# Gated delta-rule layer, shared key-value projections and forget-gated attention

A Trainium2 kernel in Tile, and a series of changes to it. Each change is traced through the code, then its result is given.

The kernel runs a gated delta-rule layer over four quarters of 512 positions, projects its output with `Wout` into `h_d`, and then builds keys, queries, values, gates and forget sums for an attention layer. `Shared.run` multiplies row blocks by column groups with seven products per group, each operand split into a high and a low float32r part so that three matmuls replace one. `prep` generators make the row parts of blocks 1 and 2 while the products of the previous block are issued, and `finish` puts delayed work such as `turn` into `pend`, which `tick` counts down. Pools with a fixed number of slots per tag hold the tiles. A tile takes its slot at its first write and gives it up after its last reader, and tracked reads and writes order the engines and the DMAs.

## The inputs

The reference program's inputs, by name, type and shape:

~~~text
x: float32 [1, 2048, 1024]
gdn_pre_norm: float32 [1, 1024]
gdn_w_in: float32 [1, 1024, 4112]
gdn_conv_w: float32 [1, 4, 3072]
gdn_a_log: float32 [1, 8]
gdn_dt_bias: float32 [1, 8]
gdn_o_norm: float32 [1, 128]
gdn_w_out: float32 [1, 1024, 1024]
gdn_post_norm: float32 [1, 1024]
kv_norm: float32 [1024]
kv_w: float32 [1024, 2056]
kv_forget_bias: float32 [8]
kv_k_norm: float32 [128]
fox_pre_norm: float32 [1, 1024]
fox_w_in: float32 [1, 1024, 2048]
fox_q_norm: float32 [1, 128]
fox_w_out: float32 [1, 1024, 1024]
fox_post_norm: float32 [1, 1024]
~~~

## The kernel

This version passes the check below. Parts that the changes do not touch are left out, as marked.

~~~python
import math
from contextlib import ExitStack
import concourse.bass as bass
import concourse.tile as tile
from concourse import mybir
from concourse.masks import make_identity
from concourse._compat import with_exitstack
F32 = mybir.dt.float32
F32R = mybir.dt.float32r
BF16 = mybir.dt.bfloat16
I32 = mybir.dt.int32
AF = mybir.ActivationFunctionType
ALU = mybir.AluOpType
PSUM = bass.MemoryType.PSUM
DRAM = bass.MemoryType.DRAM
P = 128
L = 2048
D = 1024
H = 8
KT = D // P
EPS = 1e-6
SCALE = P ** -0.5
NEG = -1e30
C_CONV = 0
C_PRE = 96
C_ON = 104
C_KVN = 105
C_FPN = 113
C_KN = 121
C_QN = 122
def f(ap):
    return ap.bitcast(F32)
class K:
    pass
def setup(k, ins):
    nc, cp = k.nc, k.cp
    k.ident = cp.tile([P, P], F32, name="ident")
    make_identity(nc, k.ident)
    k.ones = cp.tile([P, P], F32, name="ones")
    nc.gpsimd.memset(k.ones, 1.0)
    k.tri = cp.tile([P, P], F32, name="tri")
# ... lines 42 to 44 left out
    sb0 = sp.enter_context(k.tc.tile_pool(name="sb0", bufs=1, side="left"))
    low = sb0.tile([P, P], F32, name="low")
    nc.gpsimd.affine_select(out=low, in_=k.ones, pattern=[[-1, P]], compare_op=ALU.is_gt,
                            fill=0.0, base=0, channel_multiplier=1)
    k.lowr = cp.tile([P, P], F32R, name="lowr")
    nc.vector.tensor_copy(k.lowr, low)
    k.mhalf = cp.tile([P, 8], F32, name="mhalf")
    nc.gpsimd.memset(k.mhalf, -0.5)
    rows = sb0.tile([P, P], F32, name="rows")
# ... lines 54 to 61 left out
    k.cols = cp.tile([P, P], F32, name="cols")
    with k.tc.tile_pool(name="ps0", bufs=1, space=PSUM) as pp:
        pt = pp.tile([P, P], F32, name="pt0")
# ... lines 65 to 67 left out
    k.hon = cp.tile([P, 1], F32, name="hon")
    nc.vector.tensor_scalar(out=k.hon, in0=k.cols[:, C_ON:C_ON + 1], scalar1=0.5, scalar2=None, op0=ALU.mult)
    k.qns = cp.tile([P, 1], F32, name="qns")
    nc.vector.tensor_scalar(out=k.qns, in0=k.cols[:, C_QN:C_QN + 1], scalar1=SCALE, scalar2=None, op0=ALU.mult)
def softplus(k, pool, t, shape, nm):
    nc = k.nc
    def tl(s):
        return pool.tile(shape, F32, tag="sp_" + s, name=f"sp_{s}_{nm}")
# ... lines 76 to 95 left out
    return sp
def rsqrt(k, out, x, n):
    k.nc.gpsimd.tensor_tensor(out=out, in0=x, in1=k.mhalf[:, :n], op=ALU.pow)
def split(k, hi, lo, src, eng=None):
    i = k.nc.scalar.copy(hi, src)
    (eng or k.nc.vector).tensor_tensor(out=lo, in0=src, in1=f(hi), op=ALU.subtract)
    return i.ins
def mm3(nc, out, ah, al, bh, bl, start, stop):
    nc.tensor.matmul(out, ah, bh, start=start, stop=False)
    nc.tensor.matmul(out, ah, bl, start=False, stop=False)
    nc.tensor.matmul(out, al, bh, start=False, stop=stop)
def gdn(k, ins, oT_d, chain, proj_, after_proj, wg_d):
    nc, tc = k.nc, k.tc
    NQ, TB, CH = 4, 512, 4
    G = 2
    U = G * CH
    def pool(st, name, bufs, side, **kw):
        return st.enter_context(tc.tile_pool(name=name, bufs=bufs, side=side, **kw))
# ... lines 114 to 123 left out
    wab = p1.tile([P, KT, P], F32R, name="wab")
    wab_f = p1.tile([P, KT, 16], F32, name="wab_f")
    wz = p1.tile([P, P], F32, name="wab_z")
# ... lines 127 to 131 left out
    dtb = p1.tile([P, H], F32, name="dtb")
    nc.sync.dma_start(dtb, ins["gdn_dt_bias"].to_broadcast([P, H]))
    alog = p1.tile([P, H], F32, name="alog")
    nc.sync.dma_start(alog, ins["gdn_a_log"].to_broadcast([P, H]))
    negA = p1.tile([P, H], F32, name="negA")
    nc.scalar.activation(negA, alog, AF.Exp)
    nc.vector.tensor_scalar(out=negA, in0=negA, scalar1=-1.0, scalar2=None, op0=ALU.mult)
    halo = p1.tile([P, 24, 3], F32, name="halo")
    nc.gpsimd.memset(halo, 0.0)
    S = c1.tile([P, H, P], F32, name="S")
    nc.gpsimd.memset(S, 0.0)
    Tn = c1.tile([P, U, 64], F32, name="Tn")
    nc.gpsimd.memset(Tn, 0.0)
    NB = 4 * U
    NG = P // NB
    NS = 32 // NG
    unit = c1.tile([P, NS, 32], F32, name="unit")
    nc.gpsimd.memset(unit, 0.0)
    for cg in range(NG):
        un = unit[cg * NB:(cg + 1) * NB]
        nc.gpsimd.affine_select(out=un, in_=un, pattern=[[-NG, NS], [1, 32]], compare_op=ALU.not_equal,
                                fill=1.0, base=-cg, channel_multiplier=0)
    w_d = pool(chain, "gwd", 1, "left", space=DRAM).tile([32, 2, P, KT, P], F32, name="w_d")
    kept = []
    gained = [(i, kt) for i in range(4) for kt in range(KT)]
    count = [1]
    loaded = []
    def gain():
        count[0] += 1
        if count[0] % 3 == 1 and loaded:
            i, kt, wr, col = loaded.pop(0)
            nc.scalar.activation(wr, wr, AF.Copy, scale=k.cols[:, col + kt:col + kt + 1])
            nc.sync.dma_start(wg_d[i, kt], wr)
        if count[0] % 3 or not gained:
            return
        i, kt = gained.pop(0)
        wn, base, col = (("kv_w", 0, C_KVN), ("fox_w_in", 0, C_FPN), ("kv_w", D, C_KVN), ("fox_w_in", D, C_FPN))[i]
        w = ins[wn] if wn == "kv_w" else ins[wn][0]
        wr = p2.tile([P, D], F32, tag="x", bufs=4, name=f"wgr{i}_{kt}")
        nc.sync.dma_start(wr, w[kt * P:(kt + 1) * P, base:base + D])
        loaded.append((i, kt, wr, col))
    turns, first = [], {}
    def keep():
        ct, wh, wl = kept.pop(0)
        nc.sync.dma_start(w_d[ct, 0], f(wh))
        nc.sync.dma_start(w_d[ct, 1], f(wl))
    def bc(ap, n):
        return ap.unsqueeze(1).to_broadcast([ap.shape[0], n, ap.shape[-1]])
    def prep(qt):
        t0 = qt * TB
        q_ = f"q{qt}"
        xts = []
        xss = p2.tile([P, 4], F32, tag="xss", name=f"xss_{q_}")
        for tt in range(4):
            xt = p2.tile([P, D], F32, tag="x", bufs=4, name=f"x_{q_}_{tt}")
            with tc.high_priority() if qt == 0 else ExitStack():
                nc.sync.dma_start(xt, x[t0 + tt * P:t0 + (tt + 1) * P, :])
            junk = p1.tile([P, D], BF16, tag="junk", name=f"jx_{q_}_{tt}")
            nc.scalar.activation(junk, xt, AF.Square, accum_out=xss[:, tt:tt + 1])
            xts.append(xt)
        if qt == 0:
            for ct, pool_, tag, shape in ((H, c1, "Ai", [P, 32, 32]), (0, c2, "attn", [P, U, P])):
                wr = pool_.tile(shape, F32, tag=tag, name=f"wr0_{ct}").rearrange("p a b -> p (a b)")
                first[ct] = wr = wr.rearrange("p (t c) -> p t c", c=P)
                nc.sync.dma_start(wr, w_in[:, ct * P:(ct + 1) * P].rearrange("(t p) c -> p t c", p=P))
        xrs = p2.tile([P, 4], F32, tag="xrs", name=f"xrs_{q_}")
# ... lines 198 to 205 left out
        xh = [p1.tile([P, TB], F32R, tag="xh", bufs=10, name=f"xh_{q_}_{kt}") for kt in range(KT)]
        xl = [p1.tile([P, TB], F32R, tag="xl", bufs=10, name=f"xl_{q_}_{kt}") for kt in range(KT)]
        def turn(kt):
            pt = pm.tile([P, TB], F32, tag="tr", name=f"ptx_{q_}_{kt}")
            for tt in range(4):
                nc.tensor.transpose(out=pt[:, tt * P:(tt + 1) * P], in_=xts[tt][:, kt * P:(kt + 1) * P],
                                    identity=k.ident)
            g = k.cols[:, C_PRE + kt:C_PRE + kt + 1]
            nc.scalar.activation(xh[kt], pt, AF.Copy, scale=g)
            nc.vector.scalar_tensor_tensor(out=xl[kt], in0=pt, scalar=g, in1=f(xh[kt]),
                                           op0=ALU.mult, op1=ALU.subtract)
        def decay():
            pab = pq.tile([P, TB], F32, tag="kkq", name=f"pab_{q_}")
# ... lines 219 to 221 left out
            abT = p1.tile([32, TB], F32, tag="abT", name=f"abT_{q_}")
            nc.vector.tensor_copy(abT, pab[0:32, :])
            pab2 = pq.tile([P, CH, 32], F32, tag="kkq", name=f"pab2_{q_}")
            for c in range(CH):
                nc.tensor.transpose(out=pab2[:, c, :], in_=abT[:, c * P:(c + 1) * P], identity=k.ident[0:32, 0:32])
            ab2 = p1.tile([P, CH, 32], F32, tag="ab2", name=f"ab2_{q_}")
            nc.vector.tensor_copy(ab2, pab2)
            ta = p1.tile([P, CH, H], F32, tag="ta", name=f"ta_{q_}")
# ... lines 230 to 232 left out
            g = p2.tile([P, CH, H], F32, tag="g", name=f"g_{q_}")
            nc.vector.tensor_tensor(out=g, in0=sp, in1=bc(negA, CH), op=ALU.mult)
            beta = p2.tile([P, CH, H], F32, tag="beta", name=f"beta_{q_}")
# ... lines 236 to 239 left out
            gh = p2.tile([P, CH, H], F32R, tag="gh", name=f"gh_{q_}")
            nc.vector.tensor_copy(gh, g)
            gl = p2.tile([P, CH, H], F32R, tag="gl", name=f"gl_{q_}")
            nc.vector.tensor_tensor(out=gl, in0=g, in1=f(gh), op=ALU.subtract)
            pg = pq.tile([P, 2, CH * H], F32, tag="kkq", name=f"pg_{q_}")
# ... lines 245 to 247 left out
            gc = p1.tile([P, 3, CH, H], F32, tag="gc", name=f"gc_{q_}")
# ... lines 249 to 251 left out
            eg = c2.tile([P, 3, CH, H], F32, tag="eg", name=f"eg_{q_}")
            nc.scalar.activation(eg, gc, AF.Exp)
            neg = c2.tile([P, CH, H], F32, tag="neg", name=f"neg_{q_}")
# ... lines 255 to 264 left out
    def project(qt, hg, state, tiles):
# ... lines 266 to 269 left out
        At = c2.tile([P, U, P], F32, tag="At", name=f"At_{gn}")
        attn = c2.tile([P, U, P], F32, tag="attn", name=f"attn_{gn}")
        zT = c2.tile([P, G, TB], F32, tag="zT", name=f"zT_{gn}")
        rq = c2.tile([P, U], F32, tag="rq", name=f"rq_{gn}")
        brk2 = c2.tile([P, U], F32, tag="brk2", name=f"brk2_{gn}")
        def wsplit(col, nm):
            ct = col // P
            wh = p2.tile([P, KT, P], F32R, tag="wh", bufs=4, name=f"wh_{nm}")
            wl = p2.tile([P, KT, P], F32R, tag="wl", bufs=4, name=f"wl_{nm}")
# ... lines 279 to 285 left out
            else:
                wr = p2.tile([P, D], F32, tag="x", bufs=4, name=f"wr_{nm}").rearrange("p (t c) -> p t c", c=P)
# ... lines 288 to 295 left out
        def proj(col, nm):
            wh, wl = wsplit(col, nm)
            pp = pm.tile([P, TB], F32, tag="mm", name=f"pp_{nm}")
# ... lines 299 to 310 left out
        def decays(h, E):
            rg = p1.tile([P, 2, CH, P], F32R, tag="rg", name=f"rg_{q_}_{h}")
            for i, gg in enumerate(state[3:5]):
                nc.gpsimd.tensor_tensor(out=rg[:, i], in0=bc(k.tri, CH),
                                        in1=f(gg[:, :, h:h + 1]).to_broadcast([P, CH, P]), op=ALU.mult)
            pdf = pq.tile([P, CH, P], F32, tag="kkq", name=f"pdf_{q_}_{h}")
            for i in range(2):
                nc.tensor.matmul(pdf.rearrange("p a b -> p (a b)"), k.lowr,
                                 rg[:, i].rearrange("p a b -> p (a b)"), start=i == 0, stop=i == 1)
            nc.scalar.activation(E, pdf, AF.Exp)
            nc.gpsimd.affine_select(out=E, in_=E, pattern=[[0, CH], [1, P]], compare_op=ALU.is_ge,
                                    fill=0.0, base=0, channel_multiplier=-1)
        for hl in range(G):
            h = hg * G + hl
            us = slice(hl * CH, (hl + 1) * CH)
            kq = c2.tile([P, CH, 2, P], F32, tag="kq", bufs=4, name=f"kq_{q_}_{h}")
            vR = c2.tile([P, CH, P], F32, tag="vR", bufs=4, name=f"vR_{q_}_{h}")
            kd = c2.tile([P, CH, P], F32, tag="kd", bufs=4, name=f"kd_{q_}_{h}")
# ... lines 329 to 331 left out
            E = p2.tile([P, CH, P], F32, tag="E", name=f"E_{q_}_{h}")
# ... lines 333 to 336 left out
            ssn = p2.tile([P, 2, CH], F32, tag="ssn", name=f"ssn_{q_}_{h}")
            rn = p2.tile([P, 2, CH], F32, tag="rn", name=f"rn_{q_}_{h}")
            vs = p2.tile([P, CH], F32, tag="vs", name=f"vs_{q_}_{h}")
            for kind in (1, 0, 2):
# ... lines 341 to 346 left out
                def tail(h=h, hl=hl, us=us, kq=kq, vR=vR, kd=kd, E=E, ssn=ssn, rn=rn, vs=vs, kind=kind, ct=ct, nm=nm, pp=pp):
                    cx = p2.tile([P, TB + 3], F32, tag="cx", name=f"cx_{nm}")
# ... lines 349 to 352 left out
                    acc = p2.tile([P, TB], F32, tag="acc", name=f"acc_{nm}")
# ... lines 354 to 357 left out
                    th = p2.tile([P, TB], F32, tag="th", bufs=3, name=f"th_{nm}")
# ... lines 359 to 366 left out
                    def rest():
                        pt = pm.tile([P, CH, P], F32, tag="tr", name=f"pt_{nm}")
                        for c in range(CH):
                            nc.tensor.transpose(out=pt[:, c, :], in_=src[:, c, :], identity=k.ident)
                        if kind < 2:
                            for c in range(CH):
                                junk = p2.tile([P, P], BF16, tag="junk2", name=f"j_{nm}_{c}")
# ... lines 374 to 378 left out
                        if kind == 0:
# ... lines 380 to 388 left out
                            for cc in range(0, CH, 2):
                                pk = pq.tile([P, 2, 2, P], F32, tag="kkq", name=f"pk_{q_}_{h}_{cc}")
# ... lines 391 to 406 left out
        for hl in range(G):
# ... lines 408 to 411 left out
            th = p2.tile([P, TB], F32, tag="th", bufs=3, name=f"thz_{q_}_{h}")
# ... lines 413 to 416 left out
    def finish(qt, hg, state, tiles):
# ... lines 418 to 422 left out
        d1 = pd.tile([4, U, 32, 32], F32, tag="d1", name=f"d1_{gn}")
        d2 = pd.tile([4, U, 32, 32], F32, tag="d2", name=f"d2_{gn}")
        for b in range(4):
            nc.sync.dma_start(d1[b].rearrange("u s c -> s u c"), At[32 * b:32 * b + 32, :, 32 * b:32 * b + 32])
        Ai = c1.tile([P, 32, 32], F32, tag="Ai", name=f"Ai_{gn}")
        for cg in range(NG):
            nc.sync.dma_start(Ai[cg * NB:(cg + 1) * NB], d1.rearrange("b u s c -> (b u) s c"))
        Ti = c1.tile([P, NS, 32], F32, tag="Ti", name=f"Ti_{gn}")
        nc.vector.tensor_copy(Ti, unit)
        for j in range(31):
            n, w = j // NG + 1, 31 - j
            tmp = c1.tile([P, NS, 32], F32, tag="tmp", name=f"tmp_{gn}_{j}")
# ... lines 435 to 446 left out
        px = ps.tile([P, U, 32], F32, tag="sc", name=f"px_{gn}")
# ... lines 448 to 452 left out
        X1 = c1.tile([P, U, 32], F32, tag="X1", name=f"X1_{gn}")
# ... lines 454 to 456 left out
        py = ps.tile([P, U, 32], F32, tag="sc", name=f"py_{gn}")
# ... lines 458 to 468 left out
        X2 = c1.tile([P, U, 64], F32, tag="Ai", name=f"X2_{gn}")
        for v in range(0, U, 8):
            px2 = ps.tile([P, 8, 64], F32, tag="sc", name=f"px2_{gn}_{v}")
# ... lines 472 to 476 left out
        for v in range(0, U, 8):
            py2 = ps.tile([P, 8, 64], F32, tag="sc", name=f"py2_{gn}_{v}")
# ... lines 479 to 483 left out
        sso = c1.tile([P, U], F32, tag="sso", name=f"sso_{gn}")
        for c in range(CH):
            pas, os_ = [], []
            yield W_A
            for hl in range(G):
                h = hg * G + hl
                un = f"{gn}_{hl * CH + c}"
                pa = ps.tile([P, 4, P], F32, tag="sc", name=f"pa_{un}")
# ... lines 492 to 495 left out
            for hl in range(G):
                h = hg * G + hl
                un = f"{gn}_{hl * CH + c}"
                R = c2.tile([P, P], F32, tag="R", bufs=3, name=f"R_{un}")
# ... lines 500 to 503 left out
                o1 = c2.tile([P, P], F32, tag="o1", bufs=3, name=f"o1_{un}")
# ... lines 505 to 508 left out
            for hl in range(G):
                u = hl * CH + c
                nc.tensor.matmul(pas[hl][:, 2, :], At[:, u, :], Rs[hl], start=True, stop=True)
                w = c2.tile([P, P], F32, tag="w", bufs=3, name=f"w_{gn}_{u}")
# ... lines 513 to 520 left out
            for hl in range(G):
# ... lines 522 to 528 left out
                junk = c2.tile([P, P], BF16, tag="junk3", name=f"jo_{gn}_{u}")
                nc.scalar.activation(junk, vR[:, c, :], AF.Square, accum_out=sso[:, u:u + 1])
        with tc.high_priority():
            s1 = c1.tile([P, U], F32, tag="s1", name=f"s1_{gn}")
# ... lines 533 to 535 left out
            s2 = c1.tile([P, U], F32, tag="s2", name=f"s2_{gn}")
            rsqrt(k, s2, s1, U)
            nc.vector.tensor_tensor(out=s2, in0=s2, in1=rq, op=ALU.mult)
        for hl in range(G):
# ... lines 540 to 542 left out
            pt = ps.tile([P, CH, P], F32, tag="sc", name=f"pto_{q_}_{h}")
# ... lines 544 to 549 left out
            og = c1.tile([P, TB], F32, tag="og", name=f"og_{q_}_{h}")
# ... lines 551 to 572 left out
H_LAG = 3
def weave(main, sides, to_end=False):
    n = 0
    while to_end or sides:
        if next(main, main) is main:
            break
        n += 1
        for s in list(sides):
            if s[0]:
                s[0] -= 1
            else:
                s[0] = next(s[1], -1)
                if s[0] < 0:
                    sides.remove(s)
    return n
class Wout:
    def __init__(self, k, nm, oT_d, st, side, raw=None):
        self.k, self.nm, self.oT = k, nm, oT_d
        self.p2 = st.enter_context(k.tc.tile_pool(name=nm + "2", bufs=2, side=side))
        self.raw = raw or (lambda name: self.p2.tile([P, D], F32, tag="wr", bufs=3, name=name))
        self.two = []
    def open2(self, st, side):
        tc, nm = self.k.tc, self.nm
        self.p1 = st.enter_context(tc.tile_pool(name=nm + "1", bufs=1, side=side))
        self.py = st.enter_context(tc.tile_pool(name=nm + "y", bufs=2, side=side))
        self.pm = st.enter_context(tc.tile_pool(name=nm + "m", bufs=4, side=side, space=PSUM))
    def weights(self, w, post, ahead=()):
# ... lines 600 to 602 left out
        for kt in range(len(ahead), KT):
            wr = self.raw(f"{nm}wr{kt}")
            nc.sync.dma_start(wr, w[kt * P:(kt + 1) * P, :])
            wh = p1.tile([P, D], F32R, name=f"{nm}wh{kt}")
            wl = p1.tile([P, D], F32R, name=f"{nm}wl{kt}")
# ... lines 608 to 612 left out
        self.pb = p1.tile([P, D], F32, name=nm + "pb")
        nc.sync.dma_start(self.pb, post.to_broadcast([P, D]))
    def load(self, tt):
        k, p2, nc = self.k, self.p2, self.k.nc
        n = f"{self.nm}_{tt}"
        orr = self.raw("or" + n).rearrange("p (t c) -> p t c", c=P)
        nc.sync.dma_start(orr, self.oT[:, :, tt * P:(tt + 1) * P].rearrange("h p t -> p h t"))
        oh = p2.tile([P, KT, P], F32R, tag="oh", name="oh" + n)
        ol = p2.tile([P, KT, P], F32R, tag="ol", name="ol" + n)
        split(k, oh, ol, orr)
        return oh, ol
    def run(self, res, out, rstd=None):
        k, nm, py, wh, wl, pb = self.k, self.nm, self.py, self.wh, self.wl, self.pb
        nc = k.nc
        def sums(tt):
            return [self.pm.tile([P, 512], F32, tag="mm", name=f"pp{nm}_{tt}_{hf}") for hf in range(2)]
        def product(tile_, kt, hf):
            (oh, ol), pps = tile_
            mm3(nc, pps[hf], oh[:, kt], ol[:, kt], wh[kt][hf], wl[kt][hf], kt == 0, kt == KT - 1)
        def finish(tt, pps):
            n = f"{nm}_{tt}"
            rows = slice(tt * P, (tt + 1) * P)
            xr = py.tile([P, D], F32, tag="xr", name="xr" + n)
            nc.sync.dma_start(xr, res[rows, :])
            ss = py.tile([P, 2], F32, tag="ss", name="ss" + n)
            y = py.tile([P, D], F32, tag="y", name="y" + n)
# ... lines 639 to 641 left out
            s1 = py.tile([P, 1], F32, tag="s1", name="s1" + n)
            nc.vector.tensor_tensor(out=s1, in0=ss[:, 0:1], in1=ss[:, 1:2], op=ALU.add)
            nc.vector.tensor_scalar(out=s1, in0=s1, scalar1=1.0 / D, scalar2=EPS, op0=ALU.mult, op1=ALU.add)
            rs = py.tile([P, 1], F32, tag="rs", name="rs" + n)
# ... lines 646 to 677 left out
PRODUCTS = ("P1", "P6", "P7", "P5", "P2", "P4", "P3")
class Shared:
    KINDS = ("k", "q", "v", "z")
    BLOCKS = (((0, 0), (1, 1)), ((2, 2), (3, 0), (4, 1)), ((5, 2), (6, 0), (7, 1)))
    def __init__(self, k, ins, dram, wg_d, st):
        tc = k.tc
        self.k, self.ins, self.wg = k, ins, wg_d
        self.kT, self.qT, self.v, self.z, self.c = dram
        self.a1 = st.enter_context(tc.tile_pool(name="sA", bufs=1, side="left"))
        self.p1 = st.enter_context(tc.tile_pool(name="s1", bufs=1, side="left"))
        self.p2 = st.enter_context(tc.tile_pool(name="s2", bufs=2, side="left"))
        self.ph = st.enter_context(tc.tile_pool(name="sh", bufs=2, side="left", space=PSUM))
        self.rows = {}
        self.quads = {}
    def open2(self, st):
        tc = self.k.tc
        def pool(name, bufs, **kw):
            return st.enter_context(tc.tile_pool(name=name, bufs=bufs, side="right", **kw))
        self.rw = pool("tw", 3)
        self.tt = pool("tt", 1)
        self.rg = pool("tg", 3)
        self.a2 = pool("tA", 1)
        self.q1 = pool("t1", 1)
        self.q2 = pool("t2", 2)
        self.py = pool("ty", 3, space=PSUM)
        self.px = pool("tx", 3, space=PSUM)
    def prep(self, p, slot, h_d):
        k, p1, p2 = self.k, self.p1, self.p2
        nc = k.nc
        q = {}
        def load(tt):
            ht = p2.tile([P, D], F32, tag="ht", bufs=1, name=f"ht{tt}")
            nc.sync.dma_start(ht, h_d[tt * P:(tt + 1) * P, :])
            return ht
        ht = load(2 * p)
        yield
        for i in range(2):
            tt = 2 * p + i
            nc.vector.tensor_scalar(out=ht, in0=ht, scalar1=k.hrs[:, tt:tt + 1], scalar2=None, op0=ALU.mult)
            for kg in range(2):
                pt = self.ph.tile([P, 4, P], F32, tag="tr", name=f"pth{tt}_{kg}")
                for j in range(4):
                    kt = kg * 4 + j
                    nc.tensor.transpose(out=pt[:, j, :], in_=ht[:, kt * P:(kt + 1) * P], identity=k.ident)
                q[i, kg] = p2.tile([P, 4, P], F32, tag=f"q{i}{kg}", name=f"q{p}_{i}{kg}")
                nc.scalar.copy(q[i, kg], pt)
                if (i, kg) == (0, 1):
                    ht = load(2 * p + 1)
                yield
        pool = self.a2 if slot == 2 else self.a1
        def parts(src, name):
            hi = pool.tile([P, 4, P], F32R, tag=f"h{name}_{slot}", name=f"h{name}_{p}")
            lo = pool.tile([P, 4, P], F32R, tag=f"l{name}_{slot}", name=f"l{name}_{p}")
            split(k, hi, lo, src)
            self.rows[name, slot] = hi, lo
        def both(out, a, b, op):
            nc.gpsimd.tensor_tensor(out=out, in0=a, in1=b, op=op)
        s1 = p2.tile([P, 4, P], F32, tag="s1", name=f"s1_{p}")
        both(s1, q[1, 0], q[1, 1], ALU.add)
        parts(q[0, 0], "P1")
        yield
        both(q[1, 0], q[0, 0], q[1, 0], ALU.subtract)
        both(q[0, 0], s1, q[0, 0], ALU.subtract)
        parts(q[0, 0], "P6")
        yield
        parts(q[1, 0], "P7")
        yield
        parts(s1, "P5")
        yield
        parts(q[0, 1], "P2")
        yield
        parts(q[1, 1], "P4")
        yield
        both(q[0, 1], q[0, 1], q[0, 0], ALU.subtract)
        parts(q[0, 1], "P3")
        yield
    def forget_weights(self):
        k = self.k
        nc = k.nc
        self.wf = self.p1.tile([P, 12, P], F32R, name="wf")
        wz = self.p2.tile([P, 4, P], F32, tag="s1", name="wfz")
        nc.gpsimd.memset(wz[:, 0], 0.0)
        nc.gpsimd.tensor_copy(self.wf, wz[:, 0].unsqueeze(1).to_broadcast([P, 12, P]))
        wr = wz[:, 1, 0:12 * H].rearrange("p (t h) -> p t h", h=H)
        nc.sync.dma_start(wr[:, 0:KT], self.ins["kv_w"][:, 2 * D:2 * D + H].rearrange("(t p) c -> p t c", p=P))
        for kt in range(KT):
            nc.vector.tensor_scalar(out=wr[:, kt], in0=wr[:, kt], scalar1=k.cols[:, C_KVN + kt:C_KVN + kt + 1],
                                    scalar2=None, op0=ALU.mult)
        nc.vector.tensor_tensor(out=wr[:, KT:12], in0=wr[:, 4:KT], in1=wr[:, 0:4], op=ALU.subtract)
        nc.scalar.copy(self.wf[:, :, 0:H], wr)
        nc.vector.tensor_tensor(out=self.wf[:, :, H:2 * H], in0=wr, in1=f(self.wf[:, :, 0:H]), op=ALU.subtract)
        self.t = self.p1.tile([P, L // P, H], F32, name="ft")
    def forget(self, p, slot):
        k, q1 = self.k, self.q1
        nc = k.nc
        pf = self.ph.tile([P, 4, P], F32, tag="tr", name=f"pf{p}")
        for i, terms in enumerate(((("P1", 0), ("P2", 4)), (("P5", 0), ("P4", 8)))):
            for j, (name, w0) in enumerate(terms):
                for kt in range(4):
                    for n, part in enumerate(self.rows[name, slot]):
                        nc.tensor.matmul(pf[:, i], self.wf[:, w0 + kt], part[:, kt], start=i + j + kt + n == 0,
                                         stop=j + kt + n == 5, skip_group_check=True)
        fT = q1.tile([32, 2, P], F32, tag="fT", name=f"fT{p}")
        nc.vector.tensor_copy(fT, pf[0:32, 0:2])
        yield
        pf2 = self.ph.tile([P, 4, P], F32, tag="tr", name=f"pg{p}")
        for i in range(2):
            nc.tensor.transpose(out=pf2[:, i, 0:32], in_=fT[:, i], identity=k.ident[0:32, 0:32])
        f2 = q1.tile([P, 2, 2 * H], F32, tag="f2", name=f"f2{p}")
        nc.vector.tensor_copy(f2, pf2[:, 0:2, 0:2 * H])
        nc.vector.tensor_tensor(out=self.t[:, 2 * p:2 * p + 2], in0=f2[:, :, 0:H], in1=f2[:, :, H:2 * H], op=ALU.add)
    def raw(self, g):
        kind, j = g % 8 // 2, g % 2
        for hf in range(2):
            w = self.rw.tile([P, 4, 2, 256], F32, tag="w", name=f"w{g}_{hf}")
            self.k.nc.sync.dma_start(w.rearrange("p t a b -> p t (a b)"),
                                     self.wg[kind, hf * 4:hf * 4 + 4, :, j * 512:j * 512 + 512].rearrange("t p c -> p t c"))
            self.quads[g, hf] = w
    def sums(self, g, i):
        lo, hi = self.quads[g, 0], self.quads[g, 1]
        T = self.quads
        a, b = {1: (lo[:, :, 1], lo[:, :, 0]), 2: (hi[:, :, 1], T.get((g, "T1"))), 3: (hi[:, :, 1], lo[:, :, 1]),
                4: (hi[:, :, 0], T.get((g, "T2")))}[i]
        t = T[g, f"T{i}"] = T[g, "T2"] if i == 4 else self.tt.tile([P, 4, 256], F32, tag=f"T{i}", name=f"T{g}_{i}")
        self.k.nc.gpsimd.tensor_tensor(out=t, in0=a, in1=b, op=ALU.subtract)
    def columns(self, g, name):
        src = {"P1": lambda: self.quads[g, 0][:, :, 0], "P2": lambda: self.quads[g, 1][:, :, 0],
               "P3": lambda: self.quads[g, 1][:, :, 1], "P4": lambda: self.quads[g, "T4"],
               "P5": lambda: self.quads[g, "T1"], "P6": lambda: self.quads[g, "T2"],
               "P7": lambda: self.quads[g, "T3"]}[name]()
        hi = self.rg.tile([P, 4, 256], F32R, tag="gh", name=f"gh{g}_{name}")
        lo = self.rg.tile([P, 4, 256], F32R, tag="gl", name=f"gl{g}_{name}")
        split(self.k, hi, lo, src)
        return hi, lo
    def run(self, h_d):
        k, q2 = self.k, self.q2
        nc = k.nc
        NG = 8 * len(self.BLOCKS)
# ... lines 816 to 819 left out
        def tick():
            for e in list(pend):
                e[0] -= 1
                if e[0] < 0:
                    pend.remove(e)
                    e[1]()
# ... lines 826 to 828 left out
        for n in range(ahead):
            ready.append(self.columns(*work[n]))
        gates = [self.forget(*pair) for pair in self.BLOCKS[0]]
        for x in gates + gates:
            next(x, None)
        later = []
        for n, (g, name) in enumerate(work):
            b, gi = g // 8, g % 8
            pairs = self.BLOCKS[b]
            pi = n % 7
            if pi == 0:
                cc, one, X, Y = {}, {}, {}, {}
                if g + 1 < NG:
# ... lines 842 to 848 left out
            for p, slot in pairs:
                ah, al = self.rows[name, slot]
                nm = f"{g}_{p}"
                if name == "P1":
                    X[p] = self.px.tile([P, 2, 256], F32, tag="X", name=f"X{nm}")
                    one[p] = self.rg.tile([P, 256], F32, tag="one", name=f"one{nm}")
                elif name == "P6":
                    cc[p] = q2.tile([P, 2, 512], F32, tag="cc", bufs=5, name=f"cc{nm}")
                elif name == "P7":
                    Y[p] = self.py.tile([P, 2, 256], F32, tag="Y", name=f"Y{nm}")
                R = X[p][:, int(name == "P6")] if name in ("P1", "P6", "P2") else Y[p][:, int(name in ("P5", "P3"))]
# ... lines 860 to 878 left out
            if b + 1 < len(self.BLOCKS):
                nxt = self.BLOCKS[b + 1]
                if b == 0:
                    if gi == 1 and pi == 0:
                        later = [self.prep(*nxt[0], h_d)]
                    if gi in (1, 2):
                        next(later[0], None)
                    soon = nxt[1:]
                else:
                    soon = nxt
                if gi == 5 and pi == 0:
                    later = [self.prep(p, s, h_d) for p, s in soon]
                if gi in (5, 6) and pi < 5:
                    next(later[gi - 5])
                if gi == 7:
                    for x in later[:2]:
                        next(x, None)
                    if pi == 4 and len(later) > 2:
                        next(later[2])
                    if pi == 6 and len(later) > 2:
                        for _ in range(4 + 7):
                            next(later[2])
            if b and gi == 1 and pi in (0, 2, 4):
                fg = self.forget(*pairs[pi // 2])
                next(fg)
                pend.append([3, lambda fg=fg: next(fg, None)])
            if g == NG - 2 and pi == 6:
                self.gates()
        while pend:
            tick()
    def finish(self, g, p, c, pend):
# ... lines 910 to 912 left out
        n = f"{g}_{p}"
        flat = c.rearrange("p a b -> p (a b)")
        if kind in "kq":
            c8 = flat.rearrange("p (a d) -> p a d", d=P)
            ss = q2.tile([P, 8], F32, tag="kss", bufs=4, name="kss" + n)
            rs = q2.tile([P, 8], F32, tag="krs", bufs=4, name="krs" + n)
            def squares(hf):
                sq = self.q1.tile([P, 4, P], F32, tag="sq", name=f"sq{n}_{hf}")
                nc.scalar.activation(sq, c8[:, 4 * hf:4 * hf + 4], AF.Square)
                nc.vector.tensor_reduce(out=ss[:, 4 * hf:4 * hf + 4], in_=sq, axis=mybir.AxisListType.X, op=ALU.add)
            def root():
                squares(1)
                nc.vector.tensor_scalar(out=ss, in0=ss, scalar1=1.0 / P, scalar2=EPS, op0=ALU.mult, op1=ALU.add)
                rsqrt(k, rs, ss, 8)
            def norm():
                for i in range(8):
                    nc.scalar.activation(c8[:, i], c8[:, i], AF.Copy, scale=rs[:, i:i + 1])
            squares(0)
            pend.append([1, root])
            pend.append([4, norm])
            gain = k.cols[:, C_KN:C_KN + 1] if kind == "k" else k.qns
            dst = self.kT if kind == "k" else self.qT
            def turn(hh):
                pt = self.ph.tile([P, 4, P], F32, tag="tr", name=f"ptr{n}_{hh}")
                for i in range(4):
                    h, t = i // 2, i % 2
                    nc.tensor.transpose(out=pt[:, i], in_=c8[:, 4 * t + 2 * hh + h], identity=k.ident)
                kt_ = q2.tile([P, 2, 256], F32, tag="kt", name=f"kt{n}_{hh}")
                nc.scalar.activation(kt_.rearrange("p a b -> p (a b)"), pt.rearrange("p a b -> p (a b)"), AF.Copy,
                                     scale=gain)
                h0 = 4 * j + 2 * hh
                nc.sync.dma_start(dst[h0:h0 + 2, :, p * 256:p * 256 + 256].rearrange("h p t -> p h t"), kt_)
            pend.append([6, lambda: turn(0)])
            pend.append([7, lambda: turn(1)])
            return
        if kind == "z":
            for t in range(2):
                th = self.q1.tile([P, 4, P], F32, tag="sq", name=f"th{n}_{t}").rearrange("p a d -> p (a d)")
                nc.scalar.activation(th, c[:, t], AF.Tanh, scale=0.5)
                nc.vector.scalar_tensor_tensor(out=c[:, t], in0=th, scalar=1.0, in1=c[:, t], op0=ALU.add, op1=ALU.mult)
        dst = self.v if kind == "v" else self.z
        nc.sync.dma_start(dst[p * 256:p * 256 + 256, j * 512:j * 512 + 512].rearrange("(t p) c -> p t c", p=P), c)
    def gates(self):
        k, t = self.k, self.t
        nc = k.nc
        NT = L // P
        class Slices:
            def __init__(s):
                s.n = 0
            def tile(s, shape, dt, tag=None, name=None):
                if s.n == 0:
                    s.big = self.rw.tile([P, 4, 2, 256], F32, tag="w", name="small").rearrange("p t a b -> p (t a b)")
                w = 1
                for e in shape[1:]:
                    w *= e
                ap = s.big[:, s.n * P:s.n * P + w]
                s.n += (w + P - 1) // P
                return ap if len(shape) == 2 else ap.rearrange("p (a b) -> p a b", b=shape[2])
        pool = Slices()
        fb = self.q1.tile([P, H], F32, name="fb")
        nc.sync.dma_start(fb, self.ins["kv_forget_bias"].rearrange("(a h) -> a h", a=1).to_broadcast([P, H]))
        nc.vector.tensor_tensor(out=t, in0=t, in1=fb.unsqueeze(1).to_broadcast([P, NT, H]), op=ALU.add)
        nc.vector.tensor_scalar(out=t, in0=t, scalar1=-1.0, scalar2=None, op0=ALU.mult)
        nlf = softplus(k, pool, t, [P, NT, H], "f")
        pc = self.ph.tile([P, 4, P], F32, tag="tr", name="pc")
        nf = nlf.rearrange("p a b -> p (a b)")
        nc.tensor.matmul(pc[:, 0], k.tri, nf, start=True, stop=True)
        nc.tensor.matmul(pc[:, 1], k.ones, nf, start=True, stop=True)
        cc = pool.tile([P, 2 * NT, H], F32).rearrange("p (k a) b -> p k a b", k=2)
        nc.vector.tensor_copy(cc.rearrange("p k a b -> p k (a b)"), pc[:, 0:2])
        car = pool.tile([P, NT, H], F32)
        nc.vector.memset(car[:, 0], 0.0)
        for tt in range(1, NT):
            nc.vector.tensor_tensor(out=car[:, tt], in0=car[:, tt - 1], in1=cc[:, 1, tt - 1], op=ALU.add)
        cn = pool.tile([P, H, NT], F32)
        nc.vector.tensor_tensor(out=cn.rearrange("p h t -> p t h"), in0=car, in1=cc[:, 0], op=ALU.add)
        pcT = self.ph.tile([P, 4, P], F32, tag="tr", name="pcT")
        nc.tensor.transpose(out=pcT[:, 0], in_=cn.rearrange("p a b -> p (a b)"), identity=k.ident)
        cT = pool.tile([P, P], F32)
        nc.vector.tensor_copy(cT, pcT[:, 0])
        nc.sync.dma_start(self.c.rearrange("h (t p) -> (h t) p", p=P), cT)
class Attention:
    def __init__(self, k, st):
        self.k = k
        self.pa = st.enter_context(k.tc.tile_pool(name="aa", bufs=2, side="right"))
    def run(self, dram, oT_d, stl, str_, w_out, then):
# ... lines 999 to 1001 left out
        NT = L // P
        p1 = stl.enter_context(tc.tile_pool(name="a1", bufs=1, side="left"))
        p2 = stl.enter_context(tc.tile_pool(name="a2", bufs=2, side="left"))
        pv = str_.enter_context(tc.tile_pool(name="a3", bufs=2, side="right"))
        pp_o = str_.enter_context(tc.tile_pool(name="ao", bufs=2, side="right", space=PSUM))
        pp_t = str_.enter_context(tc.tile_pool(name="at", bufs=3, side="right", space=PSUM))
        pp_s = str_.enter_context(tc.tile_pool(name="as", bufs=3, side="right", space=PSUM))
        self.ahead = []
        self.raw = lambda name: p2.tile([P, 2, D], F32, tag="cd", name=name)[:, 0]
        def ahead():
            def half(pool, tag, w, bufs=None):
                nn[0] += 1
                kw = {"bufs": bufs} if bufs else {}
                return pool.tile([P, w], F32R, tag=tag, name=f"wa{nn[0]}", **kw)[:, 0:512]
            nn = [0]
            for kt in range(KT):
                if kt % 2 == 0:
                    wr = p2.tile([P, 2, D], F32, tag="cd", name=f"wra{kt}")
                    nc.sync.dma_start(wr, w_out[kt * P:(kt + 2) * P, :].rearrange("(t p) c -> p t c", p=P))
                if kt < 2:
                    hl = []
                    for j in (2 * kt, 2 * kt + 1):
                        t = p1.tile([P, 1024 + P * (j + 1)], F32R, tag=f"s2_{j}", name=f"wb{kt}_{j}")
# ... lines 1025 to 1033 left out
                else:
                    t = pa.tile([P, L], F32R, tag="cb", bufs=1, name="wb7")
# ... lines 1036 to 1048 left out
        def behind():
            return tc.issue_after(mark[-1]) if mark else ExitStack()
        raws, keys, vals, cbs, qs, cds, zs = {}, {}, {}, {}, {}, {}, {}
        def raw_load(t, h, b):
            r = raws[t, h, b] = pa.tile([P, 512], F32, tag="r", bufs=4, name=f"{t}r{h}_{b}")
            if t == "k":
                nc.sync.dma_start(r, kT_d[h, :, b * 512:b * 512 + 512])
            else:
                nc.sync.dma_start(r.rearrange("p (t c) -> p t c", c=P),
                                  v_d[b * 512:b * 512 + 512, h * P:(h + 1) * P].rearrange("(t p) c -> p t c", p=P))
        def raw_split(t, h, b):
            hi = pa.tile([P, 512], F32R, tag=t + "h", bufs=A_KV[t], name=f"{t}h{h}_{b}")
            lo = pa.tile([P, 512], F32R, tag=t + "l", bufs=A_KV[t], name=f"{t}l{h}_{b}")
            with behind():
                split(k, hi, lo, raws.pop((t, h, b)), nc.vector if (t, b) == ("k", 1) or h == 0 and t == "k" else nc.gpsimd)
            (keys if t == "k" else vals)[h, b] = hi, lo
        def load_c(h):
            cbs[h] = pa.tile([P, L], F32, tag="cb", bufs=1, name=f"cb{h}")
            nc.sync.dma_start(cbs[h], c_d[h:h + 1, :].to_broadcast([P, L]))
        def group_load(h, g):
            n = f"{h}_{g}"
            W = (g + 1) * 512
            qr = raws["q", h, g] = pa.tile([P, 512], F32, tag="r", bufs=4, name="qr" + n)
            nc.sync.dma_start(qr, qT_d[h, :, W - 512:W])
            if (h, g) == order[0]:
                cd = cds[h, g] = pa.tile([P, 512], F32, tag="r", bufs=4, name="cd" + n)
            else:
                cd = cds[h, g] = p2.tile([P, L], F32, tag="cd", name="cd" + n)
# ... lines 1077 to 1082 left out
        def group_split(h, g):
            qh = pa.tile([P, 512], F32R, tag="qh", name=f"qh{h}_{g}")
            ql = pa.tile([P, 512], F32R, tag="ql", name=f"ql{h}_{g}")
            with behind():
                split(k, qh, ql, raws.pop(("q", h, g)), nc.vector if g == 1 or h == 0 else nc.gpsimd)
            qs[h, g] = qh, ql, masked(h, g, 0)
        def masked(h, g, ii):
            w = (ii + 1) * P
            if (h, g, ii) == (0, 0, 0):
                cm = pa.tile([P, 512], F32, tag="r", bufs=4, name=f"cm{h}_{g}_{ii}")
            else:
                cm = p2.tile([P, 512], F32, tag="cm", name=f"cm{h}_{g}_{ii}")
            nc.gpsimd.affine_select(out=cm[:, 0:w], in_=cds[h, g][:, g * 512:g * 512 + w], pattern=[[-1, w]],
                                    compare_op=ALU.is_ge, fill=NEG, base=P * ii, channel_multiplier=1)
            return cm
        groups = {}
        order = [(h, g) for h in range(H) for g in range(4)]
        def scores():
# ... lines 1101 to 1106 left out
            for i, (h, g) in enumerate(order):
# ... lines 1108 to 1111 left out
                ls = p2.tile([P, 4], F32, tag="ls", bufs=4, name="ls" + n)
                Ps = []
                groups[h, g] = Ps, ls
                for ii in range(4):
                    n2 = f"{n}_{ii}"
                    w = (ii + 1) * P
                    s = p1.tile([P, g * 512 + w], F32, tag=f"s{g}_{ii}", name="s" + n2)
                    mx = p2.tile([P, 4], F32, tag="mx", name="mx" + n2)
# ... lines 1120 to 1138 left out
                    for j in range(g + 1):
# ... lines 1140 to 1142 left out
                        pp = pp_s.tile([P, 512], F32, tag="s", name=f"ps{n2}_{j}")
# ... lines 1144 to 1151 left out
                    nm = p2.tile([P, 1], F32, tag="nm", name="nm" + n2)
# ... lines 1153 to 1159 left out
        def weights(h, g, j):
# ... lines 1161 to 1164 left out
            pt = pp_t.tile([P, 512], F32, tag="pt", name=f"pt{n}")
# ... lines 1166 to 1168 left out
            ph = pv.tile([P, 512], F32R, tag="ph", bufs=A_AHEAD + 2, name=f"ph{n}")
            pl = pv.tile([P, 512], F32R, tag="pl", bufs=A_AHEAD + 2, name=f"pl{n}")
            mark.append(split(k, ph[:, cs], pl[:, cs], pt[:, cs]))
            return ph, pl, cs
        def gate_load(h, g):
            zr = zs[h, g] = pv.tile([P, 4, P], F32, tag="zr", name=f"zr{h}_{g}")
            nc.sync.dma_start(zr, z_d[g * 512:g * 512 + 512, h * P:(h + 1) * P].rearrange("(t p) c -> p t c", p=P))
        def gate(h, g):
            n = f"{h}_{g}"
            zr = zs.pop((h, g))
            rl = p2.tile([P, 4], F32, tag="rl", name="rl" + n)
            nc.vector.reciprocal(rl, groups[h, g][1])
            pg = pp_s.tile([P, 512], F32, tag="s", name="pg" + n)
# ... lines 1182 to 1185 left out
            gT = pv.tile([P, 512], F32, tag="gT", name="gT" + n)
# ... lines 1187 to 1203 left out
        for i, (h, g, j) in enumerate(steps):
# ... lines 1205 to 1223 left out
            if j == 0:
                po = pp_o.tile([P, 512], F32, tag="o", name=f"po{h}_{g}")
# ... lines 1226 to 1229 left out
            if j == 4 * g + 3:
                ot = pv.tile([P, 512], F32, tag="ot", name=f"ot{h}_{g}")
                nc.vector.tensor_tensor(out=ot, in0=po, in1=gT, op=ALU.mult)
                nc.sync.dma_start(oT_d[h, :, g * 512:g * 512 + 512], ot)
A_LEAD = 22
A_KV = {"k": 5, "v": 6}
A_AHEAD = 3
@with_exitstack
def tile_yoco(ctx, tc, *args):
# ... lines 1239 to 1242 left out
    k.cp = ctx.enter_context(tc.tile_pool(name="const", bufs=1, side="left"))
    dp = ctx.enter_context(tc.tile_pool(name="dram", bufs=1, space=DRAM))
    setup(k, ins)
    oT = dp.tile([H, P, L], F32, name="oT_d")
    h_d = dp.tile([L, D], F32, name="h_d")
    wg_d = dp.tile([4, KT, P, D], F32, name="wg_d")
    dram = (dp.tile([H, P, L], F32, name="kT_d"), dp.tile([H, P, L], F32, name="qT_d"), dp.tile([L, D], F32, name="v_d"),
            dp.tile([L, D], F32, name="z_d"), dp.tile([H, L], F32, name="c_d"))
    o2 = dp.tile([H, P, L], F32, name="o2_d")
    chain, proj_, wo, sa, ar, sb, al, ar2, wf, wf2 = (ExitStack() for _ in range(10))
    w1 = []
    def open_w1():
        w1.append(Wout(k, "wg", oT, wo, "right"))
        w1[0].open2(wo, "right")
    sides = gdn(k, ins, oT, chain, proj_, open_w1, wg_d)
    w1[0].weights(ins["gdn_w_out"][0], ins["gdn_post_norm"])
    k.hrs = k.cp.tile([P, L // P], F32, name="hrs")
    steps = w1[0].run(ins["x"][0], h_d, k.hrs)
    done = weave(steps, sides)
    chain.close()
    sh = Shared(k, ins, dram, wg_d, sa)
    sh.forget_weights()
    parts = (x for p, slot in sh.BLOCKS[0] for x in sh.prep(p, slot, h_d))
    ready = [2 * KT * (i + H_LAG) + j * KT for i in range(4) for j in range(2)]
    ready = [r for i in (0, 4) for r in [ready[i + 2] - 6] + [ready[i + 2] + 4 * j for j in range(4)]
             + [ready[i + 2] + 24 + 2 * j for j in range(7)]]
    for _ in steps:
        done += 1
        if ready and done >= ready[0]:
            ready.pop(0)
            next(parts)
    for _ in parts:
        pass
# ... lines 1276 to 1282 left out
    def load_w2(at):
        if not w2:
            w2.append(Wout(k, "wf", o2, wf, "left", at.raw))
        w2[0].two.append(w2[0].load(len(w2[0].two)))
# ... lines 1287 to 1297 left out
_INS = ["x", "gdn_pre_norm", "gdn_w_in", "gdn_conv_w", "gdn_a_log", "gdn_dt_bias", "gdn_o_norm", "gdn_w_out",
        "gdn_post_norm", "kv_norm", "kv_w", "kv_forget_bias", "kv_k_norm", "fox_pre_norm", "fox_w_in", "fox_q_norm",
        "fox_w_out", "fox_post_norm"]
_OUTS = [((1, L, D), "float32")]
def kernel(**inputs):
# ... lines 1303 to 1309 left out
    for name in _INS:
        a = _np.ascontiguousarray(inputs[name])
        arrays[f"in_{name}_dram"] = a
        args.append(nc.dram_tensor(f"in_{name}_dram", a.shape, _mybir.dt.from_np(a.dtype), kind="ExternalInput").ap())
    for i, (shape, dtype) in enumerate(_OUTS):
        dt = _mybir.dt.from_np(_np.dtype(dtype))
        args.append(nc.dram_tensor(f"out_{i}_dram", shape, dt, kind="ExternalOutput").ap())
# ... lines 1317 to 1321 left out
~~~

## The check

Each version is built for the chip and then run in the instruction-level simulator with its race detector on. The run must end, and the outputs must be finite and agree with the reference within bounds. A version can fail by a data race (a PSUM bank conflict among them), a semaphore race, a deadlock, NaN or inf, wrong values, a read of memory that it has not written, or a refusal by the build. The simulator fills memory that was never written with NaN and refuses most reads of bytes that still belong to an earlier tile. Tile gives a tile its slot at its first write; tiles of one tag take their slots in the order in which the code first writes them, while other ready work may be reordered; a deadlock over slots is found when the kernel is built.

## Change 1, to the kernel above

~~~diff
--- before.py
+++ after.py
@@ -828,9 +828,7 @@
             self.sums(0, i)
         for n in range(ahead):
             ready.append(self.columns(*work[n]))
-        gates = [self.forget(*pair) for pair in self.BLOCKS[0]]
-        for x in gates + gates:
-            next(x, None)
+        self.forget_weights()
         later = []
         for n, (g, name) in enumerate(work):
             b, gi = g // 8, g % 8
@@ -853,7 +851,7 @@
                     X[p] = self.px.tile([P, 2, 256], F32, tag="X", name=f"X{nm}")
                     one[p] = self.rg.tile([P, 256], F32, tag="one", name=f"one{nm}")
                 elif name == "P6":
-                    cc[p] = q2.tile([P, 2, 512], F32, tag="cc", bufs=5, name=f"cc{nm}")
+                    cc[p] = q2.tile([P, 2, 512], F32, tag="cc", bufs=4, name=f"cc{nm}")
                 elif name == "P7":
                     Y[p] = self.py.tile([P, 2, 256], F32, tag="Y", name=f"Y{nm}")
                 R = X[p][:, int(name == "P6")] if name in ("P1", "P6", "P2") else Y[p][:, int(name in ("P5", "P3"))]
@@ -898,7 +896,7 @@
                     if pi == 6 and len(later) > 2:
                         for _ in range(4 + 7):
                             next(later[2])
-            if b and gi == 1 and pi in (0, 2, 4):
+            if gi in (1, 3) and pi in (0, 2, 4) and pi // 2 < len(pairs) and gi == 1:
                 fg = self.forget(*pairs[pi // 2])
                 next(fg)
                 pend.append([3, lambda fg=fg: next(fg, None)])
@@ -914,22 +912,14 @@
         flat = c.rearrange("p a b -> p (a b)")
         if kind in "kq":
             c8 = flat.rearrange("p (a d) -> p a d", d=P)
-            ss = q2.tile([P, 8], F32, tag="kss", bufs=4, name="kss" + n)
-            rs = q2.tile([P, 8], F32, tag="krs", bufs=4, name="krs" + n)
-            def squares(hf):
-                sq = self.q1.tile([P, 4, P], F32, tag="sq", name=f"sq{n}_{hf}")
-                nc.scalar.activation(sq, c8[:, 4 * hf:4 * hf + 4], AF.Square)
-                nc.vector.tensor_reduce(out=ss[:, 4 * hf:4 * hf + 4], in_=sq, axis=mybir.AxisListType.X, op=ALU.add)
-            def root():
-                squares(1)
-                nc.vector.tensor_scalar(out=ss, in0=ss, scalar1=1.0 / P, scalar2=EPS, op0=ALU.mult, op1=ALU.add)
-                rsqrt(k, rs, ss, 8)
-            def norm():
-                for i in range(8):
-                    nc.scalar.activation(c8[:, i], c8[:, i], AF.Copy, scale=rs[:, i:i + 1])
-            squares(0)
-            pend.append([1, root])
-            pend.append([4, norm])
+            sq = self.q1.tile([P, 8, P], F32, tag="sq", name="sq" + n)
+            nc.scalar.activation(sq, c8, AF.Square)
+            ss = q2.tile([P, 8], F32, tag="kss", name="kss" + n)
+            nc.vector.tensor_reduce(out=ss, in_=sq, axis=mybir.AxisListType.X, op=ALU.add)
+            nc.vector.tensor_scalar(out=ss, in0=ss, scalar1=1.0 / P, scalar2=EPS, op0=ALU.mult, op1=ALU.add)
+            rs = q2.tile([P, 8], F32, tag="krs", name="krs" + n)
+            rsqrt(k, rs, ss, 8)
+            nc.vector.tensor_tensor(out=c8, in0=c8, in1=rs.unsqueeze(2).to_broadcast([P, 8, P]), op=ALU.mult)
             gain = k.cols[:, C_KN:C_KN + 1] if kind == "k" else k.qns
             dst = self.kT if kind == "k" else self.qT
             def turn(hh):
~~~

The change replaces the block-0 `forget` calls in `run` with `forget_weights`, schedules block 0's `forget` inside the loop, cuts `cc` to four buffers, and normalises `c8` at once. Two things are to be checked: whether a repeated `forget_weights` obtains its `wf` and `ft` slots and fills them before every `forget`, and whether each `cc` slot is released by its delayed `turn` reads without a cycle of waits.

The tag `wf` in `p1` has one slot. The first `forget_weights`, in `tile_yoco`, writes a tile whose only reader stands in that same call. No `forget` precedes the second call, so the old `wf` is released and the new one follows it. `wfz` takes one of two `s1` slots, whose earlier tiles were read out when `for _ in parts:` drained `prep`. The first `ft` is never written and takes no slot. Every `forget` reads the second `wf`, filled whole by the broadcast copy. The pairs served at `gi == 1` number 2, 3 and 3, so all 16 rows of `ft` are written.

A `k` or `q` tile in `cc` is read last by `turn`, on the seventh and eighth `tick`. A later `cc` tile may wait for it. `turn` needs only its own `c8`, a `kt` and a `tr` slot, and the `tr` tiles ahead of it come from `forget` and `prep`, which read no `cc`, and from earlier `turn` calls, which read earlier `cc` tiles. The slot therefore returns. `sq` gains 2 KiB while `cc` loses 4.

Verdict: it passes the check.

Result: the version passed the check.

## Change 2, on top of change 1

This one passes the check and is taken as given; a later change starts from it.

~~~diff
--- before.py
+++ after.py
@@ -154,14 +154,9 @@
     w_d = pool(chain, "gwd", 1, "left", space=DRAM).tile([32, 2, P, KT, P], F32, name="w_d")
     kept = []
     gained = [(i, kt) for i in range(4) for kt in range(KT)]
-    count = [1]
-    loaded = []
+    count = [0]
     def gain():
         count[0] += 1
-        if count[0] % 3 == 1 and loaded:
-            i, kt, wr, col = loaded.pop(0)
-            nc.scalar.activation(wr, wr, AF.Copy, scale=k.cols[:, col + kt:col + kt + 1])
-            nc.sync.dma_start(wg_d[i, kt], wr)
         if count[0] % 3 or not gained:
             return
         i, kt = gained.pop(0)
@@ -169,7 +164,8 @@
         w = ins[wn] if wn == "kv_w" else ins[wn][0]
         wr = p2.tile([P, D], F32, tag="x", bufs=4, name=f"wgr{i}_{kt}")
         nc.sync.dma_start(wr, w[kt * P:(kt + 1) * P, base:base + D])
-        loaded.append((i, kt, wr, col))
+        nc.scalar.activation(wr, wr, AF.Copy, scale=k.cols[:, col + kt:col + kt + 1])
+        nc.sync.dma_start(wg_d[i, kt], wr)
     turns, first = [], {}
     def keep():
         ct, wh, wl = kept.pop(0)
@@ -705,14 +701,10 @@
         k, p1, p2 = self.k, self.p1, self.p2
         nc = k.nc
         q = {}
-        def load(tt):
+        for i in range(2):
+            tt = 2 * p + i
             ht = p2.tile([P, D], F32, tag="ht", bufs=1, name=f"ht{tt}")
             nc.sync.dma_start(ht, h_d[tt * P:(tt + 1) * P, :])
-            return ht
-        ht = load(2 * p)
-        yield
-        for i in range(2):
-            tt = 2 * p + i
             nc.vector.tensor_scalar(out=ht, in0=ht, scalar1=k.hrs[:, tt:tt + 1], scalar2=None, op0=ALU.mult)
             for kg in range(2):
                 pt = self.ph.tile([P, 4, P], F32, tag="tr", name=f"pth{tt}_{kg}")
@@ -721,8 +713,6 @@
                     nc.tensor.transpose(out=pt[:, j, :], in_=ht[:, kt * P:(kt + 1) * P], identity=k.ident)
                 q[i, kg] = p2.tile([P, 4, P], F32, tag=f"q{i}{kg}", name=f"q{p}_{i}{kg}")
                 nc.scalar.copy(q[i, kg], pt)
-                if (i, kg) == (0, 1):
-                    ht = load(2 * p + 1)
                 yield
         pool = self.a2 if slot == 2 else self.a1
         def parts(src, name):
@@ -754,10 +744,10 @@
     def forget_weights(self):
         k = self.k
         nc = k.nc
-        self.wf = self.p1.tile([P, 12, P], F32R, name="wf")
-        wz = self.p2.tile([P, 4, P], F32, tag="s1", name="wfz")
-        nc.gpsimd.memset(wz[:, 0], 0.0)
-        nc.gpsimd.tensor_copy(self.wf, wz[:, 0].unsqueeze(1).to_broadcast([P, 12, P]))
+        self.wf = self.q1.tile([P, 12, P], F32R, name="wf")
+        wz = self.q2.tile([P, 2, 512], F32, tag="cc", bufs=4, name="wfz")
+        nc.gpsimd.memset(wz[:, 0, 0:P], 0.0)
+        nc.gpsimd.tensor_copy(self.wf, wz[:, 0, 0:P].unsqueeze(1).to_broadcast([P, 12, P]))
         wr = wz[:, 1, 0:12 * H].rearrange("p (t h) -> p t h", h=H)
         nc.sync.dma_start(wr[:, 0:KT], self.ins["kv_w"][:, 2 * D:2 * D + H].rearrange("(t p) c -> p t c", p=P))
         for kt in range(KT):
@@ -766,7 +756,7 @@
         nc.vector.tensor_tensor(out=wr[:, KT:12], in0=wr[:, 4:KT], in1=wr[:, 0:4], op=ALU.subtract)
         nc.scalar.copy(self.wf[:, :, 0:H], wr)
         nc.vector.tensor_tensor(out=self.wf[:, :, H:2 * H], in0=wr, in1=f(self.wf[:, :, 0:H]), op=ALU.subtract)
-        self.t = self.p1.tile([P, L // P, H], F32, name="ft")
+        self.t = self.q1.tile([P, L // P, H], F32, name="ft")
     def forget(self, p, slot):
         k, q1 = self.k, self.q1
         nc = k.nc
@@ -879,20 +869,20 @@
                 if b == 0:
                     if gi == 1 and pi == 0:
                         later = [self.prep(*nxt[0], h_d)]
-                    if gi in (1, 2):
+                    if gi == 1:
+                        next(later[0], None)
+                    if gi == 2:
                         next(later[0], None)
                     soon = nxt[1:]
                 else:
                     soon = nxt
                 if gi == 5 and pi == 0:
                     later = [self.prep(p, s, h_d) for p, s in soon]
-                if gi in (5, 6) and pi < 5:
+                if gi in (5, 6) and pi < 4:
                     next(later[gi - 5])
                 if gi == 7:
                     for x in later[:2]:
                         next(x, None)
-                    if pi == 4 and len(later) > 2:
-                        next(later[2])
                     if pi == 6 and len(later) > 2:
                         for _ in range(4 + 7):
                             next(later[2])
@@ -932,14 +922,13 @@
                                      scale=gain)
                 h0 = 4 * j + 2 * hh
                 nc.sync.dma_start(dst[h0:h0 + 2, :, p * 256:p * 256 + 256].rearrange("h p t -> p h t"), kt_)
-            pend.append([6, lambda: turn(0)])
-            pend.append([7, lambda: turn(1)])
+            pend.append([5, lambda: turn(0)])
+            pend.append([6, lambda: turn(1)])
             return
         if kind == "z":
-            for t in range(2):
-                th = self.q1.tile([P, 4, P], F32, tag="sq", name=f"th{n}_{t}").rearrange("p a d -> p (a d)")
-                nc.scalar.activation(th, c[:, t], AF.Tanh, scale=0.5)
-                nc.vector.scalar_tensor_tensor(out=c[:, t], in0=th, scalar=1.0, in1=c[:, t], op0=ALU.add, op1=ALU.mult)
+            th = self.q1.tile([P, 8, P], F32, tag="sq", name="th" + n).rearrange("p a d -> p (a d)")
+            nc.scalar.activation(th, flat, AF.Tanh, scale=0.5)
+            nc.vector.scalar_tensor_tensor(out=flat, in0=th, scalar=1.0, in1=flat, op0=ALU.add, op1=ALU.mult)
         dst = self.v if kind == "v" else self.z
         nc.sync.dma_start(dst[p * 256:p * 256 + 256, j * 512:j * 512 + 512].rearrange("(t p) c -> p t c", p=P), c)
     def gates(self):
@@ -1251,11 +1240,9 @@
     done = weave(steps, sides)
     chain.close()
     sh = Shared(k, ins, dram, wg_d, sa)
-    sh.forget_weights()
     parts = (x for p, slot in sh.BLOCKS[0] for x in sh.prep(p, slot, h_d))
     ready = [2 * KT * (i + H_LAG) + j * KT for i in range(4) for j in range(2)]
-    ready = [r for i in (0, 4) for r in [ready[i + 2] - 6] + [ready[i + 2] + 4 * j for j in range(4)]
-             + [ready[i + 2] + 24 + 2 * j for j in range(7)]]
+    ready = ready[0:4] + [ready[3] + 8 + 2 * i for i in range(7)] + ready[4:8] + [ready[7] + 8 + 2 * i for i in range(7)]
     for _ in steps:
         done += 1
         if ready and done >= ready[0]:
~~~

## Change 3, on top of change 2

~~~diff
--- before.py
+++ after.py
@@ -744,10 +744,10 @@
     def forget_weights(self):
         k = self.k
         nc = k.nc
-        self.wf = self.q1.tile([P, 12, P], F32R, name="wf")
-        wz = self.q2.tile([P, 2, 512], F32, tag="cc", bufs=4, name="wfz")
-        nc.gpsimd.memset(wz[:, 0, 0:P], 0.0)
-        nc.gpsimd.tensor_copy(self.wf, wz[:, 0, 0:P].unsqueeze(1).to_broadcast([P, 12, P]))
+        self.wf = self.p1.tile([P, 12, P], F32R, name="wf")
+        wz = self.p1.tile([P, 2, P], F32, name="wfz")
+        nc.gpsimd.memset(wz[:, 0], 0.0)
+        nc.gpsimd.tensor_copy(self.wf, wz[:, 0].unsqueeze(1).to_broadcast([P, 12, P]))
         wr = wz[:, 1, 0:12 * H].rearrange("p (t h) -> p t h", h=H)
         nc.sync.dma_start(wr[:, 0:KT], self.ins["kv_w"][:, 2 * D:2 * D + H].rearrange("(t p) c -> p t c", p=P))
         for kt in range(KT):
~~~

The change allocates `wf` from `p1` instead of `q1`, and `wfz` as its own `[P, 2, P]` tile in `p1` instead of in a `cc` slot of `q2`. Two things are to be checked: whether `p1` with both tiles fits in SBUF beside every pool open at the same time, and whether the `wr` view stays inside `wz[:, 1]` and apart from the zeroed `wz[:, 0]`.

Per partition, `wf` is 12 × 128 × 4 bytes, 6 KiB, and `wfz` is 1 KiB. `q1` gives back 6 KiB and `cc` keeps four slots, so the total rises by 1 KiB. During `run` the pools of `Shared` hold, in KiB, `sA` 56, `s1` 7, `s2` 24, `tw` 24, `tt` 12, `tg` 27, `tA` 28, `t1` 5.7 and `t2` 20.1, together 203.8. The printed `const` tiles add 2.6. The Trainium skill's page on SBUF gives about 208 KiB usable, which holds 206.4. While `w1` is open, its printed tiles take 112 KiB beside 87 on the left.

The memset and the broadcast copy use `wz[:, 0]`, the first 128 columns. `wr` is `wz[:, 1, 0:12 * H]`, columns 0 to 95 of the second 128, so the two never meet. The DMA writes `wr[:, 0:KT]` and the subtraction writes `wr[:, KT:12]`, so all 96 columns are written before `nc.scalar.copy(self.wf[:, :, 0:H], wr)`. The zeros fill `wf` whole before the first 16 columns of each of its 12 parts are overwritten.

Verdict: it passes the check.

Result: the version passed the check.

## Change 4, to the kernel above

~~~diff
--- before.py
+++ after.py
@@ -828,9 +828,7 @@
             self.sums(0, i)
         for n in range(ahead):
             ready.append(self.columns(*work[n]))
-        gates = [self.forget(*pair) for pair in self.BLOCKS[0]]
-        for x in gates + gates:
-            next(x, None)
+        self.forget_weights()
         later = []
         for n, (g, name) in enumerate(work):
             b, gi = g // 8, g % 8
@@ -853,7 +851,7 @@
                     X[p] = self.px.tile([P, 2, 256], F32, tag="X", name=f"X{nm}")
                     one[p] = self.rg.tile([P, 256], F32, tag="one", name=f"one{nm}")
                 elif name == "P6":
-                    cc[p] = q2.tile([P, 2, 512], F32, tag="cc", bufs=5, name=f"cc{nm}")
+                    cc[p] = q2.tile([P, 2, 512], F32, tag="cc", bufs=4, name=f"cc{nm}")
                 elif name == "P7":
                     Y[p] = self.py.tile([P, 2, 256], F32, tag="Y", name=f"Y{nm}")
                 R = X[p][:, int(name == "P6")] if name in ("P1", "P6", "P2") else Y[p][:, int(name in ("P5", "P3"))]
~~~

The change replaces the `forget` calls for `BLOCKS[0]` in `run` with a call of `forget_weights`, and reduces the `cc` buffers from five to four. Two things are to be checked: whether every slice of the `self.t` that `gates` reads is written by a `forget` call, and whether four `cc` slots suffice for the tiles still awaiting `norm` and `turn` when later ones are written.

`gates` reads all 16 rows of `t` in its first addition, where `fb` is added to `t` in place. The only writer before it is `forget`, which fills `self.t[:, 2 * p:2 * p + 2]`. After the diff `forget` is called only under `if b and gi == 1 and pi in (0, 2, 4):`. For block 0 `b` is 0, so the pairs (0, 0) and (1, 1) never reach it. Blocks 1 and 2 cover `p` 2 to 7, which are rows 4 to 15. `forget_weights` allocates a new `ft` but writes nothing into it, so rows 0 to 3, 128 bytes per partition, have no writer and still hold an earlier tile's bytes.

The `cc` tiles close without a fault. `norm` and `turn` read their own tile, its `krs` and a `tr` slot; the `tr` tiles ahead of them come from `forget` and `prep`, which read no `cc`, and from earlier `turn` calls, which read earlier `cc` tiles. Four slots therefore recycle.

The addition in `gates` reads the unwritten rows. On a chip the stale values would enter `softplus` and the running sums in `car`.

Verdict: it reads memory that it has not written, or goes out of bounds.

Result: the version read memory that it had not written, or went out of bounds.

~~~text
RuntimeError: Attempt to read data for sbuf tensor ft_15617 (id: 2795) accessed memory that's potentially conflicting with
  - vR_q3_6_12770 (line 327, id: 2340)
~~~
